# A change to a kernel

A Trainium2 kernel in raw Bass. Each change is traced through the code before it is run; then its result is given, and at the end why.

## The inputs

From the reference program:

~~~python
D_MODEL = 1024
BATCH = 1
SEQ = 256
DEPTH = 2
N_EVEN = (DEPTH + 1) // 2
N_ODD = DEPTH // 2
EPS = 1e-6
ROPE_THETA = 10000.0
Q_BLOCK = 128
GDN_HEADS = 4
GDN_DK = 128
GDN_DV = 128
GDN_CONV = 4
GDN_CHUNK = 64
GDN_QK = GDN_HEADS * GDN_DK
GDN_V = GDN_HEADS * GDN_DV
GDN_CONV_CH = 2 * GDN_QK + GDN_V
MOBA_HEADS = 4
MOBA_DH = 128
MOBA_BLOCK = 256
MOBA_TOPK = 3
MOBA_W = MOBA_HEADS * MOBA_DH
HY_SIZES = (GDN_CONV_CH, GDN_V, GDN_HEADS, GDN_HEADS, MOBA_W, MOBA_W, MOBA_W)
HY_IN = sum(HY_SIZES)
HY_SPLITS = tuple(int(i) for i in np.cumsum(HY_SIZES)[:-1])
HY_OUT = GDN_V + MOBA_W
MLA_HEADS = 8
MLA_Q_RANK = 512
MLA_KV_RANK = 256
MLA_NOPE = 128
MLA_ROPE = 64
MLA_V = 128
MLA_IN = MLA_Q_RANK + MLA_KV_RANK + MLA_ROPE
PEER_HEADS = 8
PEER_NKEYS = 128
PEER_EXPERTS = PEER_NKEYS * PEER_NKEYS
PEER_DKEY = 256
PEER_TOPK = 16
PEER_TOK_CHUNK = 128
GRID_W = 64
HEAD_DIM = 64
ATT_Q_HEADS = 8
ATT_KV_HEADS = 2
ATT_Q_W = ATT_Q_HEADS * HEAD_DIM
HY_WIDTH = 512
HY_ORDER = 2
def setup_inputs(seed=0):
    out = dict(first_inputs(seed))
    for name, value in second_inputs(seed + 1).items():
        if name != "x":
            out[name + "_2"] = value
    return out
def setup_inputs(seed=0):
    import zlib
    import numpy as np
    out = dict(_drawn_inputs(seed))
    spreads = {}
    factors = {'norm_mix': 4.912,
     'norm_ffn': 3.372,
     'gdn_o_norm': 6.533,
     'mla_q_norm': 8.0,
     'mla_kv_norm': 8.0,
     'ln_mix_2': 3.016,
     'attn_qnorm_2': 8.0,
     'attn_knorm_2': 8.0,
     'hy_b1_2': 5.589,
     'hy_b2_2': 4.136,
     'hy_b3_2': 3.303,
     'hy_freq_2': 8.0,
     'gla_b_lr_2': 2.879,
     'gla_onorm_2': 6.891,
     'ln_x_2': 8.0,
     'ln_mem_2': 8.0,
     'x_qnorm_2': 8.0,
     'x_knorm_2': 8.0,
     'ln_mlp_2': 3.728}
    for name, (base, spread) in spreads.items():
        noise = np.random.default_rng([zlib.crc32(name.encode()), seed]).standard_normal(out[name].shape)
        drawn = base * np.exp(spread * noise) if base else spread * noise
        out[name] = jnp.asarray(drawn.astype(out[name].dtype))
    for name, factor in factors.items():
        out[name] = (out[name] * factor).astype(out[name].dtype)
    return out
~~~

## The kernel

This version passes the check below. Parts that the changes do not touch are left out, as marked.

~~~python
from contextlib import ExitStack
import concourse.bass as bass
from concourse import mybir
import numpy as np
F32 = mybir.dt.float32
F32R = mybir.dt.float32r
I32 = mybir.dt.int32
U32 = mybir.dt.uint32
ALU = mybir.AluOpType
ACT = mybir.ActivationFunctionType
AX = mybir.AxisListType.X
P = 128
# ... lines 13 to 103 left out
def two_blocks(nc, a, upto=99):
    ctx = ExitStack()
    with ctx:
        S = Signals(nc, ctx)
# ... lines 108 to 163 left out
        TE, VE, SE, GE, SP = nc.tensor, nc.vector, nc.scalar, nc.gpsimd, nc.sync
# ... lines 165 to 186 left out
        before = {}
# ... lines 188 to 385 left out
        def pairs(m, lo=0, hi=None):
            hi = hi or m.shape[1]
            return [m[:, c:min(c + 2, hi), :] for c in range(lo, hi, 2)]
# ... lines 389 to 587 left out
        def plan_cols(name, w, lo, hi):
# ... lines 589 to 592 left out
            for n0 in range(lo, hi, per):
                n = min(per, hi - n0)
                plan(name, v[:, :, n0:n0 + n], kc, n)
        def plan_mod_early():
            v = a["mod_w"][0].rearrange("(c p) n -> p c n", p=P)
            for i in range(EARLY):
                for half in range(2):
                    plan("mod0", v[:, 4 * half:4 * half + 4, 512 * i:512 * i + 512], 4, 512)
                    after = {1: ones_sp, 5: x_sp}.get(2 * i + half)
                    if after:
                        before.setdefault(len(weights), []).append(after)
        def plan_hybrid():
            w = a["hy_w_in"][0]
            plan_cols("gdn_qk", w, 0, 256)
            before.setdefault(len(weights), []).append(inputs_sp)
            plan_cols("gdn_qk", w, 256, 512)
            plan_cols("gdn_qk", w, 512, 1024)
            plan("gdn_ba", w.rearrange("(c p) n -> p c n", p=P)[:, :, 2048:2056], DC, 8)
            plan_cols("gdn_v", w, 1024, 1536)
            plan_cols("gdn_z", w, 1536, 2048)
            plan_cols("moba_q", w, 2056, 2568)
            plan_cols("moba_k", w, 2568, 3080)
            plan_cols("moba_v", w, 3080, 3592)
            before.setdefault(len(weights), []).append(mod_sp)
            plan_cols("hy_out", a["hy_w_out"][0], 0, D)
        def plan_mla():
            plan_cols("mla_ckv", a["mla_w_in"][0], 512, 768)
            plan_cols("mla_cq", a["mla_w_in"][0], 0, 512)
            plan_cols("mla_kr", a["mla_kr"], 0, P)
            plan_cols("mla_kn", a["mla_ukn"], 0, 1024)
            plan_cols("mla_qr", a["mla_uqr"], 0, 512)
            plan_cols("mla_qn", a["mla_uqn"], 0, 512)
            plan_cols("mla_v", a["mla_uv"], 0, 1024)
            plan_cols("mla_qn", a["mla_uqn"], 512, 1024)
            plan_cols("mla_out", a["mla_w_out"][0], 0, D)
        def plan_peer(L):
            plan_cols("peer_q", a["peer_w_q"][L], 0, HP * P)
            plan("sub_keys", a["sub_keys"][L].rearrange("(c p) n -> p c n", p=P), HP, NKEY)
            before.setdefault(len(weights), []).append(lambda: peer_sp(L))
        def plan_second(L):
            w = a["w_in_2"][L]
            if L == 0:
                plan("hyena_net", None, 1, FT + 128, P, hyena_pieces(L))
                before.setdefault(len(weights), []).append(tables_sp)
            plan_cols("att_q", w, 0, 512)
            plan_cols("att_k", a["att_kdup"][L], 0, 256)
            plan_cols("att_v", w, 640, 768)
            plan_cols("hyena_in", w, 768, 2304)
            plan_cols("gla_qk", w, 2304, 2816)
            plan_cols("gla_v", w, 2816, 3328)
            plan_cols("gla_o", w, 3328, 3840)
            plan("gla_lr", None, DC, 64, P, decay_pieces(L))
            for i in range(3):
                if i == 2:
                    plan("mem", a["memT"].rearrange("(c p) n -> p c n", p=P), DC, T)
                plan_cols("gate", w, 3872 + i * D, 3872 + (i + 1) * D)
            for br in ("w_br_attn_2", "w_br_hyena_2", "w_br_gla_2"):
                plan_cols("branch", a[br][L], 0, D)
            plan_cols("x_k", a["x_wk_2"][L], 0, 512)
            plan_cols("mix_out", a["w_out_2"][L], 0, D)
            plan_cols("x_k", a["x_wk_2"][L], 512, D)
            plan_cols("x_v", a["x_wv_2"][L], 0, 512)
            plan_cols("x_q", a["x_wq_2"][L], 0, D)
            plan_cols("x_v", a["x_wv_2"][L], 512, D)
            if L < DEPTH - 1:
                before.setdefault(len(weights), []).append(windows_sp)
            plan_cols("x_o", a["x_wo_2"][L], 0, D)
            plan_cols("mlp1", a["mlp_w1_2"][L], 0, D_FF)
            plan_cols("mlp2", a["mlp_w2_2"][L], 0, 6 * P)
            if L < DEPTH - 1:
                plan("hyena_net", None, 1, FT + 128, P, hyena_pieces(L + 1))
            plan_cols("mlp2", a["mlp_w2_2"][L], 6 * P, D)
        DECAY = DC * 64
        def hyena_pieces(L):
            row = lambda v: v.rearrange("(a n) -> a n", a=1)
            return [(0, 64, 0, FT, a["hy_w3_2"][L]), (64, 1, 0, FT, row(a["hy_b3_2"][L])),
                    (0, 33, FT, 64, a["hy_w1_2"][L]), (0, 64, FT + 64, 64, a["hy_w2_2"][L])]
        def decay_pieces(L):
            row = lambda v: v.rearrange("(a n) -> a n", a=1)
            return [(0, P, 0, DC * 64, a["gla_lrdup"][L].rearrange("(c p) n -> p c n", p=P)),
                    (0, 16, DECAY, 256, a["gla_w_lr_2"][L, 0]), (16, 1, DECAY, 256, row(a["gla_b_lr_2"][L, 0])),
                    (32, 16, DECAY, 256, a["gla_w_lr_2"][L, 1]), (48, 1, DECAY, 256, row(a["gla_b_lr_2"][L, 1]))]
        condv = small[:, 8:16]
        mod_late_in = [big[:, SCR + 7216 + i * D:SCR + 7216 + (i + 1) * D] for i in range(2)]
        mod_late = [big[:, SCR + 9264 + i * D:SCR + 9264 + (i + 1) * D] for i in range(2)]
# ... lines 678 to 685 stand in the diff
                b = acquire("dve")
                for j in range(4):
                    m = mm(ps[:, b, j:j + 1], mod_total[i % 2][:, j * P:(j + 1) * P], C["ones"][:, 0:1],
                           start=True, stop=True)
                m.then_inc(S["tile_for_dve"], 1)
                frees(b, "mod_part")
        def mod_early_dve():
            def columns(i):
                c = slice(4 * i, 4 * i + 4)
                VE.tensor_tensor(modv[:, c], take("dve")[:, 0:4], V["mod_b"][:, c], ALU.add).then_inc(S["mod_part"], 1)
                VE.wait_ge(S["mod_part"], S.nth(VE, "mod_part"))
            for i in range(EARLY):
                for k in range(DC):
                    slot = 2 * i + k // 4
                    w = ring_slot(slot)[:, 0:RING_W // 2].rearrange("p (c n) -> p c n", c=4)[:, k % 4, :]
                    if k % 4 == 0:
                        VE.wait_ge(S[f"weights_in_{slot % RING}"], weights_in(slot))
                    signal = "mod_early" if k % 4 == 3 else "dve_step"
                    if k == 0:
                        VE.tensor_scalar(mod_total[i % 2], w, condv[:, k:k + 1], None, ALU.mult)\
                            .then_inc(S[signal], 1)
                    else:
                        VE.scalar_tensor_tensor(out=mod_total[i % 2], in0=w, scalar=condv[:, k:k + 1],
                            in1=mod_total[i % 2], op0=ALU.mult, op1=ALU.add).then_inc(S[signal], 1)
                    VE.wait_ge(S[signal], S.nth(VE, signal))
                if i >= 1:
                    columns(i - 1)
            columns(EARLY - 1)
            col = modv[:, 8:16]
            VE.scalar_tensor_tensor(out=col, in0=col, scalar=1.0, in1=V["norm_mix"][:, 0:8],
                op0=ALU.add, op1=ALU.mult).then_inc(S["dve_step"], 1)
            VE.wait_ge(S["dve_step"], S.nth(VE, "dve_step"))
        def mod_sp():
            mod = a["mod_w"][0].rearrange("(c p) n -> p c n", p=P)
            SP.wait_ge(S["roots_ready"], 2)
            for p in range(HMOD):
                if p >= 2:
                    SP.wait_ge(S["mod_sum"], p - 1)
                seg = 2 + p // DC
                SP.dma_start(mod_late_in[p % 2], mod[:, p % DC, seg * D:(seg + 1) * D])\
                    .then_inc(S[f"mod_in_{p % 2}"], 16)
        def mod_cols_pe(seg):
            TE.wait_ge(S["mod_sum"], DC * (seg + 1))
            b = acquire("act")
            for j in range(DC):
                m = mm(ps[:, b, j:j + 1], mod_late[seg % 2][:, j * P:(j + 1) * P], C["ones"][:, 0:1],
                       start=True, stop=True)
            m.then_inc(S["tile_for_act"], 1)
            frees(b, "mod_part")
        def mod_pieces_dve(lo, hi):
            for p in range(lo, hi):
                seg, c = p // DC, p % DC
                total, part = mod_late[seg % 2], mod_late_in[p % 2]
                VE.wait_ge(S[f"mod_in_{p % 2}"], 16 * (p // 2 + 1))
                if c == 0:
                    if seg >= 2:
                        VE.wait_ge(S["mod_part"], EARLY + seg - 1)
                    VE.tensor_scalar(total, part, condv[:, c:c + 1], None, ALU.mult).then_inc(S["mod_sum"], 1)
                else:
                    VE.scalar_tensor_tensor(out=total, in0=part, scalar=condv[:, c:c + 1], in1=total,
                        op0=ALU.mult, op1=ALU.add).then_inc(S["mod_sum"], 1)
                VE.wait_ge(S["mod_sum"], p + 1)
        def mod_cols_act(seg):
            c = 16 + DC * seg
            SE.activation(modv[:, c:c + DC], take("act")[:, 0:DC], ACT.Copy).then_inc(S["mod_part"], 1)
            SE.wait_ge(S["mod_part"], S.nth(SE, "mod_part"))
        def mod_dve(L, lo, hi):
            VE.wait_ge(S["mod_part"], EARLY + (hi - lo) // 2)
            m = modv[:, 48 * L:48 * L + 48]
            c = slice(4 * lo, 4 * hi)
            VE.tensor_tensor(m[:, c], m[:, c], V["mod_b"][:, 48 * L + 4 * lo:48 * L + 4 * hi],
                ALU.add).then_inc(S["dve_step"], 1)
            VE.wait_ge(S["dve_step"], S.nth(VE, "dve_step"))
            for which, norm in ((1, "norm_mix"), (4, "norm_ffn")):
                if 4 * lo <= 8 * which < 4 * hi:
                    col = m[:, 8 * which:8 * which + 8]
                    VE.scalar_tensor_tensor(out=col, in0=col, scalar=1.0, in1=V[norm][:, 8 * L:8 * L + 8],
                        op0=ALU.add, op1=ALU.mult).then_inc(S["dve_step"], 1)
                    VE.wait_ge(S["dve_step"], S.nth(VE, "dve_step"))
        def mod_from_sums_dve():
# ... lines 766 to 816 left out
        def rotate_pe(name, q, nchunk, rot, rows=P):
            TE.wait_ge(S[name], expected[name])
            for c0 in range(0, nchunk, 2):
                b = acquire("dve")
                for c in range(c0, min(c0 + 2, nchunk)):
                    m = mm(ps[:, b, (c - c0) * T:(c - c0 + 1) * T], rot, q[:, c, :], start=True, stop=True)
                m.then_inc(S["tile_for_dve"], 1)
                frees(b, "rotated")
        def rotate_dve(q, nchunk, cosv, sinv, tmp, name):
            for c0 in range(0, nchunk, 2):
                n = min(2, nchunk - c0)
                t = take("dve")[:, 0:n * T].rearrange("p (c n) -> p c n", n=T)
                bc = lambda v: v.unsqueeze(1).to_broadcast([P, n, T])
                VE.tensor_tensor(tmp[:, 0:n, :], t, bc(sinv), ALU.mult).then_inc(S["rotated"], 1)
                VE.wait_ge(S["rotated"], S.nth(VE, "rotated"))
                VE.tensor_tensor(q[:, c0:c0 + n, :], q[:, c0:c0 + n, :], bc(cosv), ALU.mult).then_inc(S["dve_step"],
                    1)
                VE.wait_ge(S["dve_step"], S.nth(VE, "dve_step"))
                signal = name if c0 + 2 >= nchunk else "dve_step"
                VE.tensor_tensor(q[:, c0:c0 + n, :], q[:, c0:c0 + n, :], tmp[:, 0:n, :], ALU.add).then_inc(S[signal],
                    1)
                VE.wait_ge(S[signal], S.nth(VE, signal))
        class Z:
            pass
        def hybrid_places():
            z = Z()
            at = lambda lo, n: big[:, SCR + lo:SCR + lo + n]
            parts = lambda v: v.rearrange("p (c n) -> p c n", n=T)
            z.pad = at(0, 12 * 260).rearrange("p (c n) -> p c n", n=260)
            z.conv = parts(at(3120, 3072))
            z.q, z.k, z.v = z.conv[:, 0:4, :], z.conv[:, 4:8, :], z.conv[:, 8:12, :]
            z.z, z.sq, z.rs = parts(at(6192, 1024)), parts(at(7216, 2048)), parts(at(9264, 2048))
            o = [11312]
            def small_place(n):
                o[0] += n
                return at(o[0] - n, n)
            by_tile = lambda n: small_place(2 * n).rearrange("p (m n) -> p m n", m=TM)
            z.ba, z.bb = by_tile(8), by_tile(8)
            z.g, z.beta, z.nbeta, z.ncum = by_tile(4), by_tile(4), by_tile(4), by_tile(4)
            z.al, z.cum, z.st = small_place(8), small_place(32), small_place(8)
            assert o[0] <= 11424
            z.ktm, z.kbeg, z.vb = (at(11424 + 1024 * k, 1024).rearrange("p (m h d) -> p m h d", m=TM, h=GH)
                                   for k in range(3))
            z.kdec = z.ktm
            z.dec, z.decT, z.R, z.N, z.NT = (at(14496 + 1024 * k, 1024).rearrange("p (g n) -> p g n", g=8)
                                             for k in range(5))
            z.wT = z.dec
            z.cos, z.sin, z.pos = (at(19616 + T * k, T) for k in range(3))
            assert 19616 + 3 * T <= SCR_N
            z.inv, z.qk, z.u = (uvr[:, 1024 * k:1024 * (k + 1)].rearrange("p (g n) -> p g n", g=8) for k in range(3))
            z.state, z.vnew = (uvr[:, 3072 + 512 * k:3584 + 512 * k].rearrange("p (h d) -> p h d", h=GH)
                               for k in range(2))
            z.o = parts(uvr[:, 4096:5120])
            z.t1, z.t2 = uvr[:, 5120:5376], uvr[:, 5376:5632]
            z.tmp = parts(uvr[:, 5632:6144])
            z.h_high = parts(uvr_r[:, 6144:8192])
            z.aq, z.ak = parts(at(0, 1024)), parts(at(1024, 1024))
            z.av = at(2048, 1024).rearrange("p (m n) -> p m n", m=TM)
            n_at = 14496 + 3 * 1024
            z.p = [parts(at(n_at + 512 * i, 512)) for i in range(2)]
            z.pt = [parts(at(n_at + 1024 + 512 * i, 512)) for i in range(2)]
            return z
        zh = hybrid_places()
        DK = 128
        lastdim = lambda v, n: v.unsqueeze(len(v.shape)).to_broadcast(list(v.shape) + [n])
        def hybrid_linears():
            x_high, x_low = zh.h_high, h_low
            yield from split_steps("gdn_qk", x_high, x_low, DC, 1024, "act", "qkv_out", first="x_split")
            yield from split_tm_steps("gdn_ba", x_high, x_low, 8, "dve", "ba_out")
            yield from split_steps("gdn_v", x_high, x_low, DC, 512, "act", "qkv_out")
            yield from split_steps("gdn_z", x_high, x_low, DC, 512, "act", "projections")
            yield from split_steps("moba_q", x_high, x_low, DC, 512, "act", "att_in")
            yield from split_steps("moba_k", x_high, x_low, DC, 512, "act", "att_in")
            yield from split_tm_steps("moba_v", x_high, x_low, 512, "act", "att_in")
        ROUNDS = 5
        MOD_PIECES = (5, 2, 5, 5, 0)
        MOD_BESIDE = (2, 2, 3)
        def hybrid_pe():
            z = zh
            run = hybrid_linears()
# ... lines 897 to 904 stand in the diff
            TE.wait_ge(S["gates_log"], S.nth(TE, "gates_log"))
            b = acquire("dve")
            for m_ in range(TM):
                mm(ps[:, b, 8 * m_:8 * m_ + 4], C["upto"], z.g[:, m_, :], start=True, stop=True)
                mm(ps[:, b, 8 * m_ + 4:8 * m_ + 8], C["later"], z.g[:, m_, :], start=True, stop=True)
            for c in range(NCH):
                r0 = GC * (c % 2)
                i = mm(ps[:, b, 16 + 4 * c:20 + 4 * c], C["blk"][:, r0:r0 + 1].to_broadcast([P, P]), z.g[:, c // 2, :],
                       start=True, stop=True)
            i.then_inc(S["tile_for_dve"], 1)
            frees(b, "gate_sums")
            TE.wait_ge(S["gate_masks"], S.nth(TE, "gate_masks"))
            for m_ in range(TM):
                b = acquire("dve")
                i = mm(ps[:, b, :], C["ones"], z.N[:, 4 * m_:4 * m_ + 4, :], start=True, stop=True)
                i.then_inc(S["tile_for_dve"], 1)
                frees(b, "gate_rows")
            linear()
            TE.wait_ge(S["qk_normed"], S.nth(TE, "qk_normed"))
            for src, pool, name in ((z.k, "act", "k_turned"), (z.v, "dve", "v_turned")):
                for m_ in range(TM):
                    b = acquire(pool)
                    for g in range(GH):
                        i = TE.transpose(ps[:, b, g * P:(g + 1) * P], src[:, g, m_ * P:(m_ + 1) * P], C["ident"])
                    i.then_inc(S[filled[pool]], 1)
                    frees(b, name)
            for lhs, rhs, name in ((z.k, z.k, "kk_out"), (z.k, z.q, "kq_out")):
                for m_ in range(TM):
                    b = acquire("dve")
                    tok = slice(m_ * P, (m_ + 1) * P)
                    for g in range(GH):
                        i = mm(ps[:, b, g * P:(g + 1) * P], lhs[:, g, tok], rhs[:, g, tok], start=True, stop=True)
                    i.then_inc(S["tile_for_dve"], 1)
                    frees(b, name)
            linear()
            TE.wait_ge(S["n_ready"], S.nth(TE, "n_ready"))
            for m_ in range(TM):
                b = acquire("act")
                for g in range(GH):
                    i = TE.transpose(ps[:, b, g * P:(g + 1) * P], z.N[:, 4 * m_ + g, :], C["ident"])
                i.then_inc(S["tile_for_act"], 1)
                frees(b, "powers")
            for r in range(ROUNDS):
                TE.wait_ge(S["powers"], expected["powers"])
                for lhs, rhs in ((z.NT, z.N),) + (((z.N, z.NT),) if r < ROUNDS - 1 else ()):
                    for m_ in range(TM):
                        b = acquire("act")
                        for g in range(4 * m_, 4 * m_ + 4):
                            i = mm(ps[:, b, (g % 4) * P:(g % 4 + 1) * P], lhs[:, g, :], rhs[:, g, :],
                                   start=True, stop=True)
                        i.then_inc(S["tile_for_act"], 1)
                        frees(b, "powers")
                squared = expected["powers"]
                if r == 3:
                    mod_cols_pe(0)
                linear()
                TE.wait_ge(S["powers"], squared)
                TE.wait_ge(S["inverse"], S.nth(TE, "inverse"))
                for m_ in range(TM):
                    b = acquire("dve")
                    for g in range(4 * m_, 4 * m_ + 4):
                        i = mm(ps[:, b, (g % 4) * P:(g % 4 + 1) * P], z.N[:, g, :], z.inv[:, g, :],
                               start=True, stop=True)
                    i.then_inc(S["tile_for_dve"], 1)
                    frees(b, "inverse_part")
            rotate_pe("att_in", z.aq, 4, C["rot128"])
            rotate_pe("att_in", z.ak, 4, C["rot128"])
            TE.wait_ge(S["inverse"], S.nth(TE, "inverse"))
            TE.wait_ge(S["k_scaled"], S.nth(TE, "k_scaled"))
            for m_ in range(TM):
                b = acquire("act")
                for g in range(GH):
                    i = mm(ps[:, b, g * P:(g + 1) * P], z.inv[:, 4 * m_ + g, :], z.vb[:, m_, g, :], start=True, stop=True)
                i.then_inc(S["tile_for_act"], 1)
                frees(b, "uw_out")
            for m_ in range(TM):
                b = acquire("act")
                for g in range(GH):
                    i = mm(ps[:, b, g * P:(g + 1) * P], z.kbeg[:, m_, g, :], z.inv[:, 4 * m_ + g, :],
                           start=True, stop=True)
# ... lines 985 to 1055 left out
        def hybrid_act():
# ... lines 1057 to 1062 left out
            SE.wait_ge(S["ones_in"], 16)
# ... lines 1064 to 1176 left out
        def hybrid_dve():
# ... lines 1178 to 1369 left out
            mod_dve(0, EARLY, 10)
# ... lines 1371 to 1375 left out
        def mla_places():
# ... lines 1377 to 1390 left out
            low = lambda lo, n: rest_r[:, lo * T:(lo + n) * T].rearrange("p (c n) -> p c n", n=T)
# ... lines 1392 to 1948 left out
        def ones_sp():
            SP.dma_start(consts[:, 0:2 * P], a["consts"][:, 0:2 * P]).then_inc(S["ones_in"], 16)
# ... lines 1951 to 1966 left out
        def second_places():
# ... lines 1968 to 1983 left out
            at = lambda lo, n: big[:, SCR + lo:SCR + lo + n]
# ... lines 1985 to 2021 left out
            split_at_ = lambda lo, n: rest_r[:, lo:lo + n].rearrange("p (c n) -> p c n", n=T)
# ... lines 2023 to 2440 left out
        def mixers_dve(L):
# ... lines 2442 to 2467 left out
            def conv_tap(j, lo, hi):
                for c in range(lo, hi):
# ... lines 2470 to 2475 left out
                VE.wait_ge(S["dve_step"], S.nth(VE, "dve_step", hi - lo))
# ... lines 2477 to 2952 left out
~~~

## The check

Each version is built for the chip and then run in the instruction-level simulator with its race detector on. The run must end, and the outputs must be finite and agree with the reference within bounds. A version can fail by a data race, a semaphore race, a deadlock, NaN or inf, wrong values, a read of memory that it has not written, or a refusal by the build. The simulator fills memory that was never written with NaN and refuses most reads of bytes that still belong to an earlier tile.

## Change 1, to the kernel above

~~~diff
--- before.py
+++ after.py
@@ -678,8 +678,8 @@
         HMOD = 3 * DC
         mod_total = [big[:, SCR + i * 512:SCR + (i + 1) * 512] for i in range(2)]
         EARLY = 4
-        def mod_early_pe():
-            for i in range(EARLY):
+        def mod_early_pe(lo, hi):
+            for i in range(lo, hi):
                 for half in range(2):
                     last_use(next_slot("mod0"), ("mod_early", 2 * i + half + 1))
                 TE.wait_ge(S["mod_early"], 2 * i + 2)
@@ -897,8 +897,9 @@
             def linear(n=1):
                 for _ in range(n):
                     next(run)
+            mod_early_pe(0, 2)
             block_norm_pe(z.sq)
-            mod_early_pe()
+            mod_early_pe(2, EARLY)
             linear(7)
             TE.wait_ge(S["squares"], S.nth(TE, "squares", 3))
             norm_pe([[c] for c in range(8)], 8, C["ones"], z.sq)
~~~

### Trace

1. The diff, in order. Hunk one turns `mod_early_pe()` into `mod_early_pe(lo, hi)` looping over `range(lo, hi)`; it touches `last_use(next_slot("mod0"), ...)`, the wait on `mod_early`, one "dve" PSUM tile per trip, `mod_total` and `C["ones"]`. Hunk two calls `mod_early_pe(0, 2)` before `block_norm_pe(z.sq)` and `mod_early_pe(2, EARLY)` after it. `EARLY` is 4, so trips 0 and 1 move ahead of the block norm.

2. Are slot indices and thresholds still right? Trip 0 records uses `("mod_early", 1)` and 2, and waits for 2. Trip 1 records 3 and 4, and waits for 4. Trips 2 and 3 wait for 6 and 8. The vector loop increments `mod_early` at `k % 4 == 3`, twice per trip, reaching 2, 4, 6, 8. `next_slot` is still called eight times in order, and a norm consumes no weight slot by its printed arguments. The counts fit.

3. Is `mod_total` overwritten early? Two buffers alternate: SCR+0..511 and SCR+512..1023. Vector trip 2 rewrites buffer 0 after `columns(0)`, whose take waits for the tile of tensor trip 0. Trip 3 rewrites buffer 1 after `columns(1)`. Tensor matmuls complete in program order, and the increment sits on the fourth one, so the overwrite is ordered.

4. Do the four matmuls break the accumulation rule? Each writes its own column `j` with start and stop both true. Clearing the bits of the bank leaves finished columns' data intact, so four values survive.

5. Can the new order deadlock? Vector trip 0 needs slots 0 and 1 and `condv`; trip 1 needs slots 2 and 3, then `columns(0)`. Tensor trip 0 needs `mod_early` 2, trip 1 needs 4, both before the vector stream takes those columns. Had the vector stream taken a norm tile first, it would be a cycle, but the call order in `hybrid_dve` and the pool in `block_norm_pe` are left out. The old order made `columns(0)` follow the norm; nothing printed proves a cycle now.

6. Who writes the other matmul operand, `C["ones"][:, 0:1]`? `ones_sp` does: `SP.dma_start(consts[:, 0:2 * P], ...).then_inc(S["ones_in"], 16)`. In `plan_mod_early` it is attached when `2 * i + half` is 1, hence between weight slots 1 and 2. Tensor trip 0 waits only for `mod_early` 2, which means that slots 0 and 1 have been consumed by the vector engine.

7. Does that imply the ones have landed? The vector stream waits on `weights_in_0` and `weights_in_1`. Both weight loads precede the ones load, so their completion says nothing about it. Trip 1 waits for slots 2 and 3, issued after the ones load. That is of no use to trip 0, which waits only for slots 0 and 1: the Trainium skill's page on DMA states that completion is not FIFO per issuing engine, and that only the full 16 means that all of a DMA's data landed.

8. Is there another path to `ones_in`? `hybrid_pe` goes from `run = hybrid_linears()` and the helper `linear` directly to `mod_early_pe(0, 2)`; no `ones_in` wait is there. The printed wait is `SE.wait_ge(S["ones_in"], 16)` in `hybrid_act`. Previously, the norm stood first on the tensor queue, and its wait, direct or through squares made after that scalar wait, could cover the later reads of ones. Trips 0 and 1 now stand before it. The body of `block_norm_pe` is left out, but a wait inside it comes too late for these reads.

9. Could `condv` carry the order? It would if the scalar engine produced it after its `ones_in` wait. Six lines before that wait are left out, as is the producer of `condv`. No printed line makes the path, and a load deliberately placed after slot 1 suits a consumer later than the first vector work.

10. The second call, trips 2 and 3, remains behind the norm and keeps its old protection. Shapes and engines of every operand are unchanged.

11. Ranking: the deadlock of step 5 rests on unseen order. The printed fault is the tensor engine's read of `consts[:, 0:1]` in trip 0 against the DMA write by `ones_sp`, with no ordering wait between them. The race detector should report it whether or not the bytes arrive in time; an unseen wait on an earlier path is the residual doubt. The forecast is a data race.

Verdict before the run: it fails with a data race (chance of passing: 23 in 100).

### Result

The version failed with a data race.

~~~text
RaceCondition: Single-core race (core 0)
READ(consts_sb) without proper synchronization with prior op WRITE(consts_sb) that updates ones_in to 16, but this READ only waited on ones_in >= 0. The prior op is SDMA packets on HWDGE queue of SP (qSPDynamicHW) engines 0,1,2,3,4,5,6,7,8,9,10,11,12,13,14,15 (#3 on engine 0).
Prior Instruction I-36360 :  SP DMACopy out=[dt.float32@consts_sb_set:[[2946, 128], [1, 256]]] in=[dt.float32@consts_set:[[2946, 128], [1, 256]]] queue=qSPDynamicHW mode=Copy oob_is_err=True cce_op=AluOpType.bypass single_packet=False ant_dge_precooked=True  update:S[ones_in]+=16
Current Instruction I-53 :  PE Matmult wait:S[mod_early]>=2 out=[dt.float32@ps_set+2048:[[4096, 128], [1, 1]]] in=[dt.float32@consts_sb_set+128:[[2946, 128], [1, 1]], dt.float32@big_set+12288:[[32768, 128], [1, 128]]] start_tensor_calc=True stop_tensor_calc=True tile_size=(128, 128) tile_position=(0, 0) 
~~~

## Trying a fix

Step 6 found this fault. The read is I-53, the tensor engine's matmul of trip 0, which waits on mod_early >= 2 and reads consts_sb at column 128; the write is I-36360, the SP load of columns 0 to 255, which alone raises ones_in to 16. A repair owes the tensor queue that wait.

~~~diff
--- before.py
+++ after.py
@@ -898,4 +898,5 @@
                 for _ in range(n):
                     next(run)
+            TE.wait_ge(S["ones_in"], 16)
             mod_early_pe(0, 2)
             block_norm_pe(z.sq)
~~~

The new wait stands on the tensor queue before both early trips, and 16 is the full count of the only printed load on ones_in, so the reads follow the landing. The load is issued between weight slots 1 and 2, before any slot that needs recycling, so the wait likely ends. The residual risk is the order of "dve" tiles: if the left-out vector code takes the norm's tile before the modulation columns, values go wrong or the queues block each other. Chance of passing: 60 in 100.

The patched version passed the check.

The run confirms that the wait ends and that the early trips' reads now follow the load; the patched version was not run on a chip. The patch cures the fault and keeps both split calls. It gives up only starting trips 0 and 1 before the ones have landed. The forecast's "before any slot that needs recycling" rested on left-out lines, since the value of `RING` is not printed.

## Why change 1 failed

The deciding rule: a wait on one load says nothing about a load issued after it. Trip 0's waits reach only slots 0 and 1, issued before the ones load, and the Trainium skill's DMA page says that only the full 16 means that a load's data has all landed. Before the change `block_norm_pe(z.sq)` stood ahead of all four trips and was likely the protection, directly or through the scalar engine's wait; its body is not printed. A chip could multiply by bytes not yet loaded and give wrong modulation columns (not run).

The trace in hindsight. The trace's forecast of a data race was right, and steps 6 to 8 decided it. One statement is false: step 11 says "read of `consts[:, 0:1]`", but the operand is column 128, still inside `0:2 * P`. Step 8 guessed how the norm protected the old order, its body being left out. Step 9 left open a path through `condv`; the message's `ones_in >= 0` settles that none reached the tensor engine. Step 5 left a deadlock open on unseen order; the patched version keeps the same split calls and ran to its end, so that doubt closes. Step 2's thresholds 2, 4, 6, 8 and step 3's two alternating buffers hold.

To carry over. When work moves ahead of another block on an engine's queue, list every operand it reads, constants included, and find the wait that still orders the read after that operand's write, on the same queue or through a signal that another engine raises after such a wait. A wait on a load that the same issuing engine issued earlier does not count.
